# A change to a kernel

A Trainium2 kernel in Tile. Each change is traced through the code before it is run; then its result is given, and at the end why.

## The inputs

From the reference program:

~~~python
D_MODEL = 1024
BATCH = 1
SEQ = 512
DEPTH = 2
N_META = 16
N_MIXERS = 2
EXPAND = 2
D_INNER = EXPAND * D_MODEL
RMS_EPS = 1e-6
N_RWKV_LAYERS = (DEPTH + 1) // 2
N_MLA_LAYERS = DEPTH // 2
RWKV_HEAD = 64
RWKV_HEADS = D_INNER // RWKV_HEAD
DECAY_LORA = 64
AAA_LORA = 64
RWKV_WIDTHS = (D_INNER, D_INNER, D_INNER, D_INNER, DECAY_LORA, AAA_LORA)
N_LERP = len(RWKV_WIDTHS)
RWKV_IN = sum(RWKV_WIDTHS)
GN_EPS = 64e-5
MLA_HEADS = 16
QK_NOPE = 128
QK_ROPE = 64
V_HEAD = 128
Q_LORA = 512
KV_LORA = 256
MLA_IN = Q_LORA + KV_LORA + QK_ROPE + D_INNER
ROPE_THETA = 10000.0
Q_BLOCK = 128
kernel_name = "hybrid_rwkv7_mla_meta_sandwich"
_drawn_inputs = setup_inputs
def setup_inputs(seed: int = 0) -> dict:
    key = jax.random.key(seed)
    ks = jax.random.split(key, 24)
    f32 = jnp.float32
    nrm = lambda k, shape, s: jax.random.normal(k, shape, f32) * s
    NR, NM = N_RWKV_LAYERS, N_MLA_LAYERS
    return {
        "x": nrm(ks[0], (BATCH, SEQ, D_MODEL), 1.0),
        "meta_tokens": nrm(ks[1], (N_META, D_MODEL), 1.0),
        "norm_pre": 1.0 + nrm(ks[2], (DEPTH, D_MODEL), 0.02),
        "norm_post": 1.0 + nrm(ks[3], (DEPTH, D_MODEL), 0.02),
        "rwkv_mu": jax.random.uniform(ks[4], (NR, N_LERP, D_MODEL), f32),
        "rwkv_w_in": nrm(ks[5], (NR, D_MODEL, RWKV_IN), D_MODEL ** -0.5),
        "rwkv_w0": -2.0 + nrm(ks[6], (NR, D_INNER), 0.5),
        "rwkv_w2": nrm(ks[7], (NR, DECAY_LORA, D_INNER), 0.5 * DECAY_LORA ** -0.5),
        "rwkv_a0": nrm(ks[8], (NR, D_INNER), 0.1),
        "rwkv_a2": nrm(ks[9], (NR, AAA_LORA, D_INNER), 0.5 * AAA_LORA ** -0.5),
        "rwkv_k_k": 0.85 + nrm(ks[10], (NR, D_INNER), 0.05),
        "rwkv_k_a": 1.0 + nrm(ks[11], (NR, D_INNER), 0.05),
        "rwkv_r_k": nrm(ks[12], (NR, D_INNER), 0.1),
        "rwkv_ln_w": 1.0 + nrm(ks[13], (NR, D_INNER), 0.02),
        "rwkv_ln_b": nrm(ks[14], (NR, D_INNER), 0.02),
        "rwkv_w_out": nrm(ks[15], (NR, D_INNER, D_MODEL), D_INNER ** -0.5),
        "mla_w_in": nrm(ks[16], (NM, D_MODEL, MLA_IN), D_MODEL ** -0.5),
        "mla_q_norm": 1.0 + nrm(ks[17], (NM, Q_LORA), 0.02),
        "mla_w_q_up": nrm(ks[18], (NM, Q_LORA, MLA_HEADS * (QK_NOPE + QK_ROPE)), Q_LORA ** -0.5),
        "mla_kv_norm": 1.0 + nrm(ks[19], (NM, KV_LORA), 0.02),
        "mla_w_kv_up": nrm(ks[20], (NM, KV_LORA, MLA_HEADS * (QK_NOPE + V_HEAD)), KV_LORA ** -0.5),
        "mla_w_out": nrm(ks[21], (NM, D_INNER, D_MODEL), D_INNER ** -0.5),
    }
def setup_inputs(seed=0):
    import zlib
    import numpy as np
    out = dict(_drawn_inputs(seed))
    spreads = {}
    factors = {'rwkv_k_k': 3.247,
     'rwkv_ln_w': 2.969,
     'mla_q_norm': 5.321,
     'mla_kv_norm': 3.479,
     'rwkv_ln_b': 3.634}
    for name, (base, spread) in spreads.items():
        noise = np.random.default_rng([zlib.crc32(name.encode()), seed]).standard_normal(out[name].shape)
        drawn = base * np.exp(spread * noise) if base else spread * noise
        out[name] = __import__('jax').numpy.asarray(drawn.astype(out[name].dtype))
    for name, factor in factors.items():
        out[name] = (out[name] * factor).astype(out[name].dtype)
    return out
~~~

## The kernel

This version passes the check below. Parts that the changes do not touch are left out, as marked.

~~~python
from contextlib import ExitStack
import concourse.bass as bass
import concourse.tile as tile
from concourse import mybir
F32 = mybir.dt.float32
F32R = mybir.dt.float32r
F16 = mybir.dt.float16
AF = mybir.ActivationFunctionType
ALU = mybir.AluOpType
PSUM = bass.MemoryType.PSUM
D = 1024
# ... lines 12 to 17 stand in the diff
RMS_EPS = 1e-6
GN_EPS = 64e-5
KAPPA = 0.6065306597126334
class Par:
    off = {}
# ... lines 23 to 34 left out
class Places:
    prior = {}
    def __init__(self, pool, bufs):
        self.pool, self.bufs, self.rings = pool, bufs, {}
    def tile(self, shape, dt, name, tag=None):
        t = self.pool.tile(list(shape), dt, name=name, tag=tag or name)
        ring = self.rings.setdefault(tag or name, [])
        if len(ring) >= self.bufs:
            Places.prior[t.tensor.name] = ring[-self.bufs]
        ring.append(t.tensor.name)
        return t
class K:
# ... lines 47 to 52 left out
    def pool(self, name, bufs, space=None, ctx=None):
        kw = {} if space is None else {"space": space}
        return Places((ctx or self.ctx).enter_context(self.tc.tile_pool(name=name, bufs=bufs, **kw)), bufs)
    def consts(self):
        nc = self.nc
# ... lines 58 to 64 stand in the diff
        for i, (name, x) in enumerate((("eps_gn", GN_EPS), ("one", 1.0), ("eps_rms", RMS_EPS))):
            t = scalars[:, i : i + 1]
            setattr(self, name, t)
            nc.gpsimd.memset(t, x)
    def load(self, nc):
        nc.sync.dma_start(self.par, self.a["par"])
        yield
        nc.sync.dma_start(self.ident, self.a["cst"][:, 0:128])
# ... lines 73 to 77 left out
        nc.vector.tensor_copy(self.bones, self.center)
        nc.vector.scalar_tensor_tensor(self.center, self.center, -1.0 / 64, self.ident, ALU.mult, ALU.add)
# ... lines 80 to 83 left out
    def split(self, hi, lo, x):
        nc = self.nc
        nc.scalar.activation(hi, x, AF.Copy)
        nc.vector.tensor_tensor(lo, x, hi, ALU.subtract)
# ... lines 88 to 90 left out
        self.flow, self.name = flow, name
# ... lines 92 to 95 left out
class Flow:
    TICK, BUSY = 10.24 / 3, 3060
# ... lines 98 to 100 left out
    def __init__(self, nc):
# ... lines 102 to 107 left out
        self.ring, self.before, self.closed, self.read = {}, {}, {}, {}
# ... lines 109 to 113 left out
        self.part, self.port = {}, (0.0, 0.0)
        self.cut = {}
    def psum(self, pool, shape, name, tag, bufs):
        t = pool.tile(list(shape), F32, name=name, tag=tag)
        r = self.ring.setdefault(tag, [])
        if len(r) >= bufs:
            self.before[t.tensor.name] = r[len(r) - bufs]
        r.append(t.tensor.name)
        return t
    def note(self, eng, method, args, kw):
        aps = [x for x in list(args) + list(kw.values()) if isinstance(x, bass.AP)]
        if not aps:
            self.step.append(Op(eng, (method, args, kw), 1.3, set(), set(), set(), set()))
# ... lines 127 to 129 left out
        outs = {k for x in (out, kw.get("accum_out")) if x is not None for k in self.keys(x)}
# ... lines 131 to 148 left out
    def later(self, stage):
        self.waiting.append(stage)
    def takers(self):
        while True:
# ... lines 153 to 155 left out
            yield from self.waiting.pop(0)
    def keys(self, x):
        name = x.tensor.name
        cut = self.cut.get(name)
# ... lines 160 to 164 left out
    def event(self, key):
        self.step[-1].events.append(key) if self.step else self.events.add(key)
    def last(self, t):
        self.step[-1].closes.append(t.tensor.name)
    def until(self, *keys):
        return lambda: all(k in self.events for k in keys)
# ... lines 171 to 214 left out
        elif op.eng in self.TAIL and op.part != self.part.get(op.eng, 0):
# ... lines 216 to 236 left out
    def issue(self, step, i, t):
        op = step.pop(i)
        eng = getattr(self.real, op.eng)
        for method, args, kw in op.calls:
            getattr(eng, method)(*args, **kw)
        if op.eng == "tensor":
            for run, fill, cols in op.cost:
# ... lines 244 to 251 left out
                part = 1.0 if i == j else (j * self.TICK - self.fill) / run
# ... lines 253 to 297 left out
    def run(self, stages):
        stages = [[g, None, None] for g in stages]
        while True:
            best, known = None, len(self.events)
            for i, s in enumerate(stages):
                if s[0] is None and s[1] is None:
                    continue
                if s[1] is None:
                    if s[2] is not None and not s[2]():
# ... lines 307 to 309 left out
                    while True:
                        c = next(s[0], self)
                        if c is self:
                            s[0] = None
                            break
                        if c is not None and not c():
# ... lines 316 to 320 left out
                    if s[1] is None:
                        continue
                for j in range(len(s[1])):
                    t = self.start(s[1], j)
                    if t is None:
# ... lines 326 to 328 left out
                    if best is None or t < best[0] - (self.SLACK if i > best[1] else -self.SLACK):
                        best = (t, i, j)
            if best is None and len(self.events) > known:
                continue
            if best is None:
                assert all(s[0] is None and s[1] is None for s in stages), [
# ... lines 335 to 342 left out
class Op:
    def __init__(self, eng, call, cost, outs, ins, reads, banks):
        self.eng, self.calls, self.cost, self.outs, self.ins, self.reads, self.banks = eng, [call], cost, outs, ins, reads, banks
        self.events, self.closes = [], []
        self.part, self.shares = 0, False
        self.wide = False
# ... lines 349 to 355 stand in the diff
        self.g, self.feed = g, feed
        self.nc = self.flow = flow
        for n, m in (("v", NP), ("c", NP), ("a", NP), ("yr", NP)):
            setattr(g, "d_" + n, [g.dp((128, T), n) for _ in range(m)])
# ... lines 360 to 362 left out
        self.l = {n: g.pool(f"b{n}", n, ctx=cx) for n in (1, 2, 3, 4)}
        self.st = {}
        nc = g.nc
        self.masks = m = self.l[1].tile([128, 10, 64], F16, name="masks", tag="masks")
# ... lines 367 to 372 stand in the diff
        return self.flow.psum(self.g.banks[tag], (128, cols), self.g.nm(tag), tag, bufs)
    def one(self):
        return self.psum("pw", 512, 4)
# ... lines 376 to 391 stand in the diff
        yield self.flow.until("x")
        yield from self.g.load(nc)
        for i in range(2):
            raw = self.tl(1, (128, 320), ("Mb", "Qb")[i])
# ... lines 396 to 401 left out
        self.flow.cut[self.bank.tensor.name] = 128
        self.flow.cut[self.outs.tensor.name] = 256
        self.flow.warm = self.bank[:, 256:512], m[:, 0:128], m[:, 128:384]
    def norm(self):
        g, nc, a, tl = self.g, self.nc, self.g.a, self.tl
        wide = []
        for bufs, tag, n in ((2, "SV", 2), (2, "KBt", 2), (3, "MR", 2), (1, "KB", 2), (3, "ALR", 3), (3, "ALR", 3), (1, "vx", 1), (1, "M", 1)):
            t = tl(bufs, (128, 576 * n if n > 1 else T + 1), tag)
            wide += [t[:, 576 * i : 576 * i + T + 1] for i in range(n)]
        xs, self.u = [], []
        for k in range(KT):
            self.u.append(wide[2 * k][:, 0 : T + 1])
            xs.append(wide[2 * k + 1][:, 0:T])
# ... lines 415 to 421 left out
        part = [tl(1, (128, T), "P"), tl(1, (128, T), "gx")]
        nc.scalar.preload_act_table_set(EXP_LN)
        for k in range(KT):
            if k < 2:
                nc.scalar.activation(part[k], xs[k], AF.Square)
            else:
                sq = tl(1, (128, T), ("c", "a")[k % 2])
                nc.scalar.activation(sq, xs[k], AF.Square)
                yield
                (nc.gpsimd if k in (3, 5) else nc.vector).tensor_tensor(part[k % 2], part[k % 2], sq, ALU.add)
            yield
        out = self.two()
        for i in range(2):
            for (q, v), (b, e) in zip(out, HALVES):
                nc.tensor.matmul(v, g.ones, part[i][:, b:e], start=(i == 0), stop=(i == 1))
            yield
        rstd = tl(1, (128, T), "ysq")
        for (q, v), (b, e) in zip(out, HALVES):
            nc.scalar.activation(rstd[:, b:e], v, AF.Ln, bias=g.eps_rms, scale=1.0 / D)
            nc.last(q)
        nc.scalar.activation(rstd, rstd, AF.Exp, scale=-0.5)
        yield
        nc.event("norm")
        for k in range(KT):
# ... lines 446 to 448 left out
            nc.gpsimd.tensor_tensor(self.dx[k], u[:, :T], u[:, 1:], ALU.subtract)
# ... lines 450 to 454 left out
    def place(self):
        tl, R = self.tl, F32R
        wide = []
        for bufs, tag, n in ((2, "SV", 2), (2, "KBt", 2), (3, "MR", 2), (3, "MR", 2), (3, "ALR", 3), (2, "Qd", 2), (2, "Qd", 2)):
            t = tl(bufs, (128, 576 * n), tag, R)
# ... lines 460 to 463 left out
    def lerps(self, lane):
        g, nc, tl = self.g, self.nc, self.tl
# ... lines 466 to 493 left out
        nc.event(("lerps", lane))
# ... lines 495 to 509 left out
    def gemm(self):
        o, flow = self.order(), self.flow
        yield self.flow.until(("x", 2, 0))
        yield from self.multiply(o[:3], ("pg", "pw", "pw"))
        for n, x in enumerate(o[3:]):
            kind, j = x
            early = kind == "lora" or n % 2 and (kind == "v" or kind == "g" and ("within", NP - 1, 1) in flow.events and (j < 10 or ("finish", NP - 1) in flow.events))
            yield from self.multiply([x], ("pw" if early else "pg",))
# ... lines 518 to 521 left out
    def multiply(self, group, where):
        g, nc, flow = self.g, self.nc, self.flow
        outs = []
        for w in where:
            outs.append(self.two(w))
        X = {"v": 2, "k": 1, "r": 0, "g": 3}
        for i in range(2):
            for kk in range(4):
                k = 4 * i + kk
                for (kind, j), out in zip(group, outs):
# ... lines 532 to 534 left out
                    whi, wlo = (t[:, kk * 128 : kk * 128 + 128] for t in self.feed.W[((kind, j), i)])
                    for h, (b, e) in enumerate(HALVES):
# ... lines 537 to 540 left out
                        if kk == 3 and h:
# ... lines 542 to 545 left out
    def evacuate(self, dst, out, f=AF.Copy, **kw):
        nc = self.nc
        for (q, v), (b, e) in zip(out, HALVES):
            nc.scalar.activation(dst[:, b:e], v, f, **kw)
            nc.last(q)
    def out_v(self, j, out):
        o = self.tl(1, (128, T), "gx")
        self.evacuate(o, out)
        self.nc.sync.dma_start(self.g.d_v[j], o)
        self.nc.event(("v", j))
        yield
    def out_k(self, p, out):
        if p >= 2:
            yield self.flow.until(("prepare", p - 2))
        o = self.st.setdefault(p, {})["k"] = self.tl(2, (128, T), "k")
# ... lines 561 to 567 stand in the diff
    def out_lora(self, c, out):
        nc, tl = self.nc, self.tl
        full = tl(1, (128, T), "P")
        self.evacuate(full, out, AF.Tanh if c == 4 else AF.Copy)
        yield
        hi = tl(2, (128, T), "o", F32R)
        nc.scalar.activation(hi, full, AF.Copy)
        st = self.lora[c]
        nc.vector.tensor_copy(st[H0], hi[H0])
        nc.vector.tensor_tensor(st[H1], full[H1], hi[H1], ALU.subtract)
        nc.event(("lora", c))
        yield
# ... lines 580 to 589 stand in the diff
            nc.sync.dma_start(t, g.a["w2a2"][j])
            return t
        raw = read(lane)
        yield flow.until(("lora", 4), ("lora", 5), ("lerps", 0), ("lerps", 1))
        for j in range(lane, NP, 2):
            whi, wlo = (tl(1, (128, 256), t, F32R) for t in names[1:3])
            nc.scalar.activation(whi, raw, AF.Copy)
            nc.vector.tensor_tensor(wlo, raw, whi, ALU.subtract)
# ... lines 598 to 601 left out
            for i, (c, name) in enumerate(((4, "w0"), (5, "a0"))):
                out = self.two()
                ws = slice(i * 128, (i + 1) * 128)
# ... lines 605 to 610 left out
                if i == 0:
                    o = tl(2, (128, T), "o")
                    nc.vector.tensor_tensor_scan(o, self.rmask, s, 0.0, ALU.mult, ALU.add)
# ... lines 614 to 616 left out
        if lane:
# ... lines 618 to 634 left out
    def out_g(self, p, out):
        g, nc, tl = self.g, self.nc, self.tl
        if p < 8:
            x, s = (g.xrp.tile([128, T], F32, name=g.nm("gx"), tag=f"x{z}{p}") for z in "hl")
        else:
            x = tl(1, (128, T), ("sq", "inv")[p % 2])
        self.evacuate(x, out)
        yield
        if p >= 8:
            yield self.flow.until(("gate", p - 2) if p >= 10 else ("sides", NP - 1), ("prepare", NP - 1))
            s = tl(1, (128, T), ("vx", "KB")[p % 2])
        nc.scalar.activation(s, x, AF.Exp, scale=-1.0)
        yield
        nc.scalar.activation(s, s, AF.Ln, bias=g.one)
        yield
        nc.scalar.activation(s, s, AF.Exp, scale=-1.0)
        (nc.gpsimd if p < 8 else nc.vector).tensor_tensor(s, s, x, ALU.mult)
        self.later.append((p, s))
        nc.event(("silu", p))
        yield
    def gate(self):
        g, nc, tl = self.g, self.nc, self.tl
        ys = []
        yield self.flow.until(("prepare", NP - 1))
        for p in range(NP):
            for i in range(len(ys) + p, min(p + 2, NP)):
                yield self.flow.until(("finish", i))
                ys.append(tl(2, (128, T), "k"))
# ... lines 663 to 677 left out
            nc.vector.tensor_tensor(l, y, h, ALU.subtract)
# ... lines 679 to 695 left out
            for t, d in zip(self.place_y(p), g.d_y):
                nc.sync.dma_start(t.bitcast(F32), d[p])
            nc.event(("Y", p))
            yield
    def prepare(self):
# ... lines 701 to 719 stand in the diff
            yield
            nc.scalar.activation(inv, inv, AF.Ln)
            nc.scalar.activation(inv, inv, AF.Exp, scale=-0.5)
# ... lines 723 to 739 stand in the diff
            yield
            nc.vector.tensor_tensor(tmp, k, tmp, ALU.mult)
            yield
            kk = inv
            nc.vector.scalar_tensor_tensor(kk, k, g.p("k_k", p), inv, ALU.mult, ALU.mult)
            if p >= 1:
                yield self.flow.until(("sides", p - 1), ("products", p - 1))
            if p == 2:
                yield self.flow.until(("v", NP - 1))
# ... lines 749 to 781 stand in the diff
            nc.event(("prepare", p))
            yield
    def within(self):
        for p in range(NP):
# ... lines 786 to 790 left out
            yield from self.products(p)
            self.nc.event(("products", p))
            yield
    def sides(self):
        for p in range(NP):
# ... lines 796 to 800 left out
            yield from self.side(p)
    def blocks(self):
        nc = self.nc
        yield self.flow.until(("lerps", 0))
        for n in ("Mb", "Qb"):
            t = self.l[1].tile([128, 9, 128], F16, name=n, tag=n)
# ... lines 807 to 810 left out
        self.Lb = self.tl(1, (128, 9, 128), "Lb", F16)
        nc.gpsimd.memset(self.Lb, 0.0)
        yield
        self.X = [self.tl(1, (128, 9, 128), f"X{lv}", F16) for lv in range(2)]
        self.X += [self.tl(2, (128, 9, 128), "o", F16) for _ in range(2)]
        for lv in range(4):
            nc.gpsimd.memset(self.X[lv], 0.0)
            for hs in (H0, H1):
                nc.vector.tensor_copy(self.X[lv][hs, :, hs], bc(self.id16[hs], 9))
                yield
        self.Xs = self.l[1].tile([128, 9, 32], F16, name="Xs", tag="Xs")
        self.Qd, self.Sd = [], [self.tl(1, (128, 128), f"Sd{i}") for i in range(4)]
        for t in self.Sd:
            self.flow.cut[t.tensor.name] = 64
            nc.gpsimd.memset(t, 0.0)
        yield
    def invert(self, lane):
        flow = self.flow
        if lane == 0:
            yield from self.blocks()
            for n in ("Tm", "Mh", "Q"):
                setattr(self, n, self.tl(1, (128, 9, 64), n, F16))
            for t in (self.Tm, self.Mh, self.Q):
                flow.cut[t.tensor.name] = CUT * 64
            for t in (self.Mb, self.Qb, self.Lb, *self.X):
                flow.cut[t.tensor.name] = CUT * 128
            flow.cut[self.Xs.tensor.name] = CUT * 32
# ... lines 838 to 844 stand in the diff
        s = self.st[p]
        KB, ALR, vx = s["KB"], s["ALR"], s["vx"]
        mI, mS = self.mI, self.mS
# ... lines 848 to 930 stand in the diff
        yield
    def inverse(self, p, lane):
        nc = self.nc
        c0, c1 = ((0, CUT), (CUT, 9))[lane]
        nn = c1 - c0
        M = self.st[p]["M"][:, c0:c1]
        Mb, Qb, Lb, Mh, Tm, Q = (t[:, c0:c1] for t in (self.Mb, self.Qb, self.Lb, self.Mh, self.Tm, self.Q))
        nc.scalar.activation(Mh, M, AF.Copy)
        yield
        for hs in (H0, H1):
            nc.gpsimd.tensor_tensor(Lb[hs, :, hs], M[hs], Mh[hs], ALU.subtract)
            nc.vector.tensor_tensor(Mb[hs, :, hs], Mh[hs], bc(self.id16[hs], nn), ALU.add)
            yield
        for hs in (H0, H1):
            nc.vector.tensor_tensor(Qb[hs, :, hs], Mb[hs, :, hs], bc(self.mQ[hs], nn), ALU.mult)
        yield
        def product(rhs, *lhs, n=64):
            q = self.one()
            qv = q[:, 0 : nn * n].rearrange("p (c t) -> p c t", t=n)
            for ci in range(nn):
                for i, l in enumerate(lhs):
                    nc.tensor.matmul(qv[:, ci, :], l[:, ci, :], rhs(ci), start=(i == 0), stop=(i == len(lhs) - 1))
            return q, qv
        def half(v, b, i):
            return v.rearrange("p (c o b) -> p c o b", o=2, b=b)[:, :, i, :]
        flat = lambda t: t.rearrange("p c t -> p (c t)")
        I = self.id16
        q, v = product(lambda ci: I, Mb)
        nc.vector.tensor_tensor(Tm, v, bc(self.mL[0], nn), ALU.mult)
        nc.last(q)
        yield
        for lv in range(1, 6):
            b = 1 << lv
            x = self.Xs[:, c0:c1]
            x4 = x.rearrange("p c (g b) -> p c g b", b=b)
            m = half(self.mL[lv], b, 0)
            q, v = product(lambda ci: half(Tm[:, ci, :], b, 0), Mb, n=32)
            nc.vector.tensor_tensor(x4, v.rearrange("p c (g b) -> p c g b", b=b),
                                    m.unsqueeze(1).to_broadcast([128, nn, 32 // b, b]), ALU.mult)
            nc.last(q)
            if lv < 5:
                X = self.X[lv - 1][:, c0:c1]
                for hs in (H0, H1):
                    nc.scalar.activation(X[hs, :, hs].rearrange("p c (g o b) -> p c g o b", o=2, b=b)[:, :, :, 0, :], x4[hs], AF.Copy)
            yield
            q, v = product(lambda ci: x[:, ci, :], Qb, n=32)
            nc.scalar.activation(half(flat(Tm), b, 0), v.rearrange("p c (g b) -> p (c g) b", b=b), AF.Copy)
# ... lines 978 to 981 left out
            q, v = product(lambda ci: half(Qb[:, ci, :], b, 1), X)
            nc.scalar.activation(half(flat(Qb), b, 1), v.rearrange("p c (g b) -> p (c g) b", b=b), AF.Copy)
# ... lines 984 to 987 left out
        q, v = product(lambda ci: Tm[:, ci, :], Mb, Lb)
        yield
        for hs in (H0, H1):
            nc.scalar.activation(Tb[hs, :, hs], Tm[hs], AF.Copy)
        for hs in (H0, H1):
            nc.vector.tensor_tensor(Eb[hs, :, hs], bc(self.id16[hs], nn), v[hs], ALU.subtract)
        nc.last(q)
        yield
        q, v = product(lambda ci: I, Tb)
# ... lines 997 to 999 left out
        if p >= 2:
            yield self.flow.until(("recur", p - 2) if lane else ("chunk", p - 2, CUT - 1))
        if p == 1:
            yield self.flow.until(("v", NP - 1))
        if p < 2 and p == len(self.Qd):
            t = self.tl(2, (128, 9, 128), "Qd")
            self.flow.cut[t.tensor.name] = CUT * 128
            self.Qd.append(t)
            for hs, other in ((H0, H1), (H1, H0)):
                nc.gpsimd.memset(t[hs, :, other], 0.0)
            yield
        Qd = self.st[p]["Qd"] = self.Qd[p % 2]
        q, v = product(lambda ci: Q[:, ci, :], Eb)
        for hs in (H0, H1):
            nc.vector.scalar_tensor_tensor(Qd[hs, c0:c1, hs], v[hs], -1.0, Q[hs], ALU.mult, ALU.subtract)
        nc.last(q)
        nc.event(("within", p, lane))
        yield
    def chunk(self, p, ci, x, xs, y):
# ... lines 1019 to 1026 stand in the diff
            return x[(H0, H1)[h], h * 64 : h * 64 + 64]
        state = lambda i: self.Sd[(0, 1, 0, 1, 2, 3, 2, 3)[i - 1]]
        nc.tensor.matmul(x, flat(ALR[:, ci, 0:2]), flat(SV[:, ci]), start=True, stop=True)
        nc.vector.tensor_copy(xs[H0], own(x, 0))
        nc.scalar.activation(xs[H1], own(x, 1), AF.Copy)
        yield
        u = x[:, 0:64]
        nc.tensor.matmul(u, s["Qd"][:, ci, :], xs, start=True, stop=True)
        nc.scalar.activation(SV[H0, ci, 0, :], u[H0], AF.Copy)
        nc.vector.tensor_copy(SV[H1, ci, 1, :], u[H1])
        yield
        Sd = state(ci) if ci else None
        if ci < 8:
            nc.tensor.matmul(x, KBt[:, ci, :], flat(SV[:, ci]), start=True, stop=True)
            for hs, h in heads:
                if ci:
                    nc.vector.scalar_tensor_tensor(SV[hs, ci + 1, h, :], Sd[hs, hs], PC[hs], own(x, h), ALU.mult, ALU.add)
                else:
                    nc.vector.tensor_copy(SV[hs, 1, h, :], own(x, h))
# ... lines 1046 to 1052 stand in the diff
        nc, tl, flow = self.nc, self.tl, self.flow
        for p in range(NP):
            if lane == 0:
                yield flow.until(("within", p, 0), ("sides", p), ("v", NP - 1))
                if p >= 2:
                    yield flow.until(("finish", p - 2))
                self.st[p]["Y"] = tl(2, (128, T), "Y")
            else:
                yield flow.until(("chunk", p, CUT - 1), ("within", p, 1))
# ... lines 1062 to 1073 stand in the diff
                if ci == 8:
                    nc.event(("recur", p))
                yield
    def finish(self):
        g, nc, tl = self.g, self.nc, self.tl
        for p in range(NP):
            yield self.flow.until(("prepare", p))
            yield self.flow.until(("recur", p))
            Y = self.st[p]["Y"]
            sq = tl(1, (128, T), "ysq")
# ... lines 1084 to 1093 stand in the diff
            yield
            nc.scalar.activation(rs, rs, AF.Exp, scale=-0.5)
            yield
            nc.vector.scalar_tensor_tensor(Y, Y, g.p("ln_w", p), rs, ALU.mult, ALU.mult)
            yield
            nc.vector.scalar_tensor_tensor(Y, Y, g.p("ln_b", p), bv, ALU.add, ALU.add)
            nc.sync.dma_start(g.d_yr[p], Y)
            nc.event(("finish", p))
            del self.st[p]
# ... lines 1103 to 1115 left out
CUT = 4
EXP_LN = "natural_log_exp_and_others"
EXP_TANH = "exp_and_others"
class Feed:
    def __init__(self, g, flow, ctx):
        self.g, self.nc, self.flow = g, flow, flow
# ... lines 1122 to 1126 left out
    def add(self, key, src, slots, base=0):
# ... lines 1128 to 1131 left out
        self.units[z].append((key, src, n, self.held.get(n)))
        self.held[n] = key
    def load(self, z):
        nc, flow, units = self.nc, self.flow, self.units[z]
# ... lines 1136 to 1139 left out
        for u, src, _, _ in units:
            place = self.spare.get(u)
            if place is None:
# ... lines 1143 to 1150 left out
            raw = self.raw[u] = raw()[:, 0 : src.shape[1]]
            nc.sync.dma_start(raw, src)
# ... lines 1153 to 1157 left out
    def split(self, z):
        nc, flow = self.nc, self.flow
        for u, _, n, before in self.units[z]:
# ... lines 1161 to 1166 left out
            hi, lo = (self.pools[n].tile([128, 512], F32R, name=self.g.nm("w"), tag=f"w{z}{n}")[:, 0 : raw.shape[1]] for z in "hl")
# ... lines 1168 to 1173 left out
class Layer1:
# ... lines 1175 to 1183 left out
    def switch(self, cx):
        g, nc, flow = self.g, self.nc, self.flow
        yield flow.until("gemm0", "gated", "finished")
        cx.close()
        cp = g.pool("cc", 1)
# ... lines 1189 to 1206 left out
        self.m, self.u, self.sums = {}, {}, {}
# ... lines 1208 to 1274 left out
        nc, flow = self.nc, self.flow
        ks = list(ks)
        for n, k, item, qs in self.runs(group, ks, run):
# ... lines 1278 to 1295 left out
    def gemm(self):
        g, nc, flow = self.g, self.nc, self.flow
# ... lines 1298 to 1306 left out
        flow.warm = None
# ... lines 1308 to 1354 left out
        O = self.O
# ... lines 1356 to 1369 left out
    def out_o(self, j, out):
# ... lines 1371 to 1379 left out
        else:
            sq = self.tp.tile([128, T], F32, name=self.g.nm("sq"), tag=f"sq{j % 2}")
# ... lines 1382 to 1385 left out
    def out_half(self, j, h, out):
# ... lines 1387 to 1391 left out
        sq = self.tp.tile([128, HT], F32, name=self.g.nm("sqh"), tag=f"sqh{j}{h}")
        nc.scalar.activation(sq, v, AF.Square)
        self.sums[j, h] = sq
# ... lines 1395 to 1403 left out
    def chain(self, h):
        g, nc, flow = self.g, self.nc, self.flow
# ... lines 1406 to 1415 left out
        nc.scalar.activation(rs, rs, AF.Exp, scale=-0.5)
        yield
        q = self.bank("py")
        for j in range(KT):
# ... lines 1420 to 1423 left out
            sq = self.tp.tile([128, HT], F32, name=g.nm("sqn"), tag=f"sqn{h}{j % 2}")
# ... lines 1425 to 1431 left out
        nc.scalar.activation(rs, rs, AF.Exp, scale=-0.5)
        yield
        for j in range(KT):
# ... lines 1435 to 1439 left out
            hi, lo = (t[:, b:e] for t in self.u[j])
# ... lines 1441 to 1448 left out
    def latent_kv(self):
        g, nc, flow = self.g, self.nc, self.flow
        yield flow.until("latents")
        raw, sq = [self.sg(8 + j) for j in range(2)], [self.sg(2 + j) for j in range(2)]
# ... lines 1453 to 1460 left out
        qs = [self.bank("pc"), self.bank("py")]
# ... lines 1462 to 1469 left out
        nc.scalar.activation(rs, rs, AF.Exp, scale=-0.5)
        yield
        for j in range(2):
            x = raw[j]
            nc.vector.scalar_tensor_tensor(x, x, g.p("kv_norm", j), rs, ALU.mult, ALU.mult)
            hi, lo = self.ckv[j] = self.xr(4 + j)
# ... lines 1476 to 1484 left out
    def rope_k(self):
        g, nc, flow = self.g, self.nc, self.flow
# ... lines 1487 to 1500 left out
        hi, lo = self.krope = self.xr(6)
# ... lines 1502 to 1505 left out
    def latent_q(self):
        g, nc, flow = self.g, self.nc, self.flow
        raw, sq = [], []
# ... lines 1509 to 1532 left out
        for j in range(4):
            x = raw[j][:, NM:]
            nc.vector.scalar_tensor_tensor(x, x, g.p("q_norm", j), rs[:, NM:], ALU.mult, ALU.mult)
            hi, lo = self.cq[j] = self.xr(j)
# ... lines 1537 to 1542 left out
    def head_wv(self, t):
        nc, flow = self.nc, self.flow
# ... lines 1545 to 1548 left out
        V = self.V[t] = [x.rearrange("p (k c) -> p k c", c=256) for x in self.pair("V", 1024)]
        for kts in ((1, 2), (3, 4), (0,)):
            q = self.bank()
            for i, kt in enumerate(kts):
                t0 = 0 if kt == 0 else NM + 128 * (kt - 1)
# ... lines 1554 to 1563 left out
            if kts[0]:
                v = q.rearrange("p (k c) -> p k c", c=256)
                hi, lo = (x[:, kts[0] - 1 : kts[0] + 1, :] for x in V)
            else:
                v, v0 = q[0:NM, 0:256], self.V0[t % 2]
                hi, lo = v0[0:NM], v0[32 : 32 + NM]
# ... lines 1570 to 1576 left out
        nc, flow = self.nc, self.flow
# ... lines 1578 to 1590 left out
    def head_qn(self, h):
        nc, flow = self.nc, self.flow
# ... lines 1593 to 1597 left out
        hi, lo = self.q[h] = self.pair("q", 512)
# ... lines 1599 to 1604 left out
        nc, flow = self.nc, self.flow
# ... lines 1606 to 1616 left out
        nc, flow = self.nc, self.flow
# ... lines 1618 to 1638 left out
        nc, flow = self.nc, self.flow
# ... lines 1640 to 1648 left out
        nc, flow = self.nc, self.flow
# ... lines 1650 to 1659 left out
    def scores(self):
        g, nc, flow = self.g, self.nc, self.flow
        self.P = {}
        for h in range(NP):
# ... lines 1664 to 1667 left out
            for i in (3, 2, 1, 0):
# ... lines 1669 to 1671 left out
                qs = slice(128 * i, 128 * i + 128)
# ... lines 1673 to 1692 left out
                p = self.P[h, i] = self.hp.tile([128, n], F32, name=g.nm("P"), tag=f"P{i}{z}")
# ... lines 1694 to 1700 left out
    def values(self):
        g, nc, flow = self.g, self.nc, self.flow
        for h in range(NP):
            vc = slice(128 * (h % 2), 128 * (h % 2) + 128)
            PT = {}
            for kt in (4, 3, 2, 1, 0):
# ... lines 1707 to 1717 left out
                if kt:
                    hi, lo = PT[kt] = [self.hp.tile([128, n], F32R, name=self.g.nm("PT"), tag=f"PT{z}{kt}") for z in "hl"]
                else:
                    p0 = self.P0
                    hi, lo = p0[0:NM], p0[64 : 64 + NM]
# ... lines 1723 to 1728 left out
            V = self.V[h // 2]
            o = self.bank("pc")
            for kt in range(1, 5):
                cs = slice(128 * (kt - 1), 512)
# ... lines 1733 to 1744 left out
    def parts(self):
        g, nc, flow = self.g, self.nc, self.flow
        for h in range(NP):
# ... lines 1748 to 1752 left out
            lo = g.xrp.tile([128, 512], F32R, name=g.nm("O"), tag=f"x{z}{k}")
# ... lines 1754 to 1762 left out
        g, nc, flow = self.g, self.nc, self.flow
# ... lines 1764 to 1773 left out
    def out_p(self, j, q):
        g, nc, flow = self.g, self.nc, self.flow
        yield flow.until("parts")
        m = self.m[j] = self.sg(j)[:, 0:512]
        nc.scalar.activation(m, q, AF.Copy, scale=g.p("norm_post1", j))
# ... lines 1779 to 1782 left out
        else:
            sq = self.qk.tile([128, 512], F32, name=g.nm("sq"), tag="kh")
# ... lines 1785 to 1788 left out
    def out_p_half(self, h, q):
        g, nc = self.g, self.nc
        v, ts = q[:, 0:256], slice(256 * h, 256 * h + 256)
        if h == 0:
            self.m[7] = self.sg(7)[:, 0:512]
        sq = self.sums[8, h] = self.qk.tile([128, 256], F32, name=g.nm("sq"), tag="kl")
# ... lines 1795 to 1801 left out
    def closing(self, h):
        g, nc, flow = self.g, self.nc, self.flow
        yield flow.until(("last", h), "recall")
        ts = slice(256 * h, 256 * h + 256)
# ... lines 1806 to 1811 left out
        nc.scalar.activation(rs, rs, AF.Exp, scale=-0.5)
# ... lines 1813 to 1835 left out
        flow = Flow(g.nc)
# ... lines 1837 to 1868 left out
def trig():
# ... lines 1870 to 1872 left out
    inv = np.exp(f(-math.log(10000.0)) * np.arange(32, dtype=f) / f(32))
# ... lines 1874 to 1876 left out
def prep(inputs):
# ... lines 1878 to 1891 left out
    src = {"norm_pre0": f("norm_pre")[0], "norm_pre1": f("norm_pre")[1], "norm_post0": f("norm_post")[0],
# ... lines 1893 to 1935 left out
~~~

## The check

Each version is built for the chip and then run in the instruction-level simulator with its race detector on. The run must end, and the outputs must be finite and agree with the reference within bounds. A version can fail by a data race, a semaphore race, a deadlock, NaN or inf, wrong values, a read of memory that it has not written, or a refusal by the build. The simulator fills memory that was never written with NaN and refuses most reads of bytes that still belong to an earlier tile. Tile gives a tile its slot at its first write; tiles of one tag take their slots in the order in which the code first writes them, while other ready work may be reordered; a deadlock over slots is found when the kernel is built. The race detector takes semaphore waits and drains, with what follows from them, as order. Queue order serves between TensorE's matmuls and transposes, except in the row-tile case below; on another engine it does not order a compute instruction's write after an earlier compute instruction's read, whatever the distance. It also counts as data races, when nothing orders them, two engines on one PSUM bank and 32-partition quadrant, reads included; two matmuls from different row tiles of one tiling mode into one bank and quadrant; and two Pool instructions in which different Q7 cores both read or both write the same 16 partitions, the cores being counted from each operand's start partition. A wait on an engine's compute instruction covers its earlier compute instructions. Most reads of SBUF or PSUM bytes last written under another tensor's name are refused, padding included.

## Change 1, to the kernel above

~~~diff
--- before.py
+++ after.py
@@ -12,6 +12,7 @@
 DI = 2048
 T = 528
 NM = 16
+TP = 576
 KT = 8
 NP = 16
 HT = 264
@@ -58,7 +59,7 @@
         cp = self.cp = self.pool("consts", 1)
         self.par = cp.tile([128, Par.n], F32, name="par")
         self.ones, self.ident, self.center = (cp.tile([128, 128], F32, name=n) for n in ("ones", "ident", "center"))
-        self.bones = cp.tile([128, 128], F32R, name="bones")
+        self.bones = cp.tile([128, 128], F32, name="bones")
         self.omka = cp.tile([128, NP], F32, name="omka")
         nc.gpsimd.memset(self.ones, 1.0)
         scalars = cp.tile([128, 3], F32, name="scalars")
@@ -349,7 +350,7 @@
 def bc(m, n):
     return m.unsqueeze(1).to_broadcast([m.shape[0], n, m.shape[1]])
 def chunks(t):
-    return t[:, NM:T].rearrange("p (c t) -> p c t", t=64), t[:, 0:NM]
+    return t.rearrange("p (c t) -> p c t", t=64)
 H0, H1 = slice(0, 64), slice(64, 128)
 class Layer0:
     def __init__(self, g, cx, flow, feed):
@@ -367,6 +368,8 @@
         self.mI, self.mS = m[:, 0, :], m[:, 1, :]
         self.mL = [m[:, 2 + i, :] for i in range(6)]
         self.mQ, self.id16 = m[:, 8, :], m[:, 9, :]
+        for tag, bufs in (("sq", 1), ("inv", 1), ("c", 1), ("a", 1), ("vx", 1), ("r", 2), ("r", 2)):
+            nc.gpsimd.memset(self.tl(bufs, (128, TP), tag)[:, T:TP], 0.0)
     def tl(self, bufs, shape, tag, dt=F32):
         return self.l[bufs].tile(list(shape), dt, name=self.g.nm(tag), tag=tag)
     def psum(self, tag, cols, bufs):
@@ -376,16 +379,10 @@
     def two(self, tag="pw"):
         qs = [self.psum(tag, 512, 4 if tag == "pw" else 2) for _ in HALVES]
         return [(q, q[:, 0:HT]) for q in qs]
-    def headsum(self, x, high, low, eng):
-        nc = self.nc
-        hi, lo = self.tl(1, (128, T), high, F32R), self.tl(1, (128, T), low, F32R)
-        nc.scalar.activation(hi, x, AF.Copy)
-        eng.tensor_tensor(lo, x, hi, ALU.subtract)
-        yield
+    def headsum(self, x):
         out = [(q, v, slice(b, e)) for (q, v), (b, e) in zip(self.two(), HALVES)]
-        for part in (hi, lo):
-            for q, v, ts in out:
-                nc.tensor.matmul(v, self.g.bones, part[:, ts], start=part is hi, stop=part is lo)
+        for q, v, ts in out:
+            self.nc.tensor.matmul(v, self.g.bones, x[:, ts], start=True, stop=True)
         return out
     def tables(self):
         nc = self.nc
@@ -561,7 +558,7 @@
         self.evacuate(o, out)
         yield
     def out_r(self, p, out):
-        o = self.st[p]["r"] = self.tl(2, (128, T), "r")
+        o = self.st[p]["r"] = self.tl(2, (128, TP), "r")
         self.evacuate(o, out)
         self.nc.event(("project", p))
         yield
@@ -580,10 +577,10 @@
     def decays(self, lane):
         g, nc, tl, flow = self.g, self.nc, self.tl, self.flow
         if lane == 0:
-            m = self.rmask = tl(1, (128, 9 * 64), "X0", F16)[:, 0:T]
-            nc.gpsimd.memset(m, 1.0)
-            nc.gpsimd.memset(m[:, 0:1], 0.0)
-            nc.gpsimd.memset(m[:, NM:T].rearrange("p (c t) -> p c t", t=64)[:, :, 0:1], 0.0)
+            w = tl(1, (128, TP), "X0", F16)
+            self.rmask = w[:, 0:T]
+            nc.gpsimd.memset(w, 1.0)
+            nc.gpsimd.memset(chunks(w)[:, :, 0:1], 0.0)
         names = (("Tm", "Q", "Lb", "P", "sq"), ("Mh", "c", "a", "KB", "inv"))[lane]
         def read(j):
             t = tl(1, (128, 256), names[0])
@@ -701,19 +698,21 @@
         g, nc, tl = self.g, self.nc, self.tl
         yield self.flow.until(("lerps", 0), ("lerps", 1), "decays2")
         for p in range(NP):
-            c = tl(1, (128, T), "c")
-            at = tl(1, (128, T), "a")
+            cz, az = tl(1, (128, TP), "c"), tl(1, (128, TP), "a")
+            c, at = cz[:, 0:T], az[:, 0:T]
             nc.sync.dma_start(c, g.d_c[p])
             nc.sync.dma_start(at, g.d_a[p])
             yield
             yield self.flow.until(("project", p))
             s = self.st[p]
-            k, r = s["k"], s["r"]
+            k, rz = s["k"], s["r"]
+            r = rz[:, 0:T]
             sq = tl(1, (128, T), "sq")
             nc.scalar.activation(sq, k, AF.Square, scale=g.p("k_k", p))
             yield
-            sums = yield from self.headsum(sq, "inv", "P", nc.gpsimd)
-            inv = tl(1, (128, T), "inv")
+            sums = self.headsum(sq)
+            iz = tl(1, (128, TP), "inv")
+            inv = iz[:, 0:T]
             for q, v, ts in sums:
                 nc.vector.tensor_scalar(inv[:, ts], v, 1e-24, None, ALU.max)
                 nc.last(q)
@@ -723,17 +722,15 @@
             yield
             P = tl(1, (128, 9, 65), "P")
             nc.gpsimd.memset(P[:, :, 0:1], 1.0)
-            cm, c0 = chunks(c)
-            nc.scalar.activation(P[:, 1:9, 1:65], cm, AF.Exp, scale=-KAPPA)
-            nc.scalar.activation(P[:, 0, 1 : NM + 1], c0, AF.Exp, scale=-KAPPA)
+            nc.scalar.activation(P[:, :, 1:65], chunks(cz), AF.Exp, scale=-KAPPA)
             yield
             IP = c
             nc.scalar.activation(IP, c, AF.Exp, scale=KAPPA)
-            PC = s["PC"] = tl(4, (128, 9), "PC")
-            nc.gpsimd.tensor_copy(PC[:, 0:1], P[:, 0, NM : NM + 1])
-            nc.gpsimd.tensor_copy(PC[:, 1:9].unsqueeze(2), P[:, 1:9, 64:65])
-            yield
-            tmp = tl(1, (128, T), "sq")
+            PC = s["PC"] = tl(4, (128, 8), "PC")
+            nc.gpsimd.tensor_copy(PC.unsqueeze(2), P[:, 0:8, 64:65])
+            yield
+            tz = tl(1, (128, TP), "sq")
+            tmp = tz[:, 0:T]
             nc.gpsimd.tensor_scalar(tmp, at, g.p("k_a", p), g.omka[:, p : p + 1], ALU.mult, ALU.add)
             yield
             nc.gpsimd.tensor_tensor(at, at, IP, ALU.mult)
@@ -749,33 +746,25 @@
             if p >= 3:
                 yield self.flow.until(("recur", p - 3))
             yield self.flow.until(("v", p))
-            vx = tl(1, (128, T), "vx")
-            nc.sync.dma_start(vx, g.d_v[p])
+            vx = tl(1, (128, TP), "vx")
+            nc.sync.dma_start(vx[:, 0:T], g.d_v[p])
             KB = s["KB"] = tl(1, (128, 9, 2, 64), "KB")
             ALR = s["ALR"] = tl(3, (128, 9, 3, 64), "ALR")
-            nc.gpsimd.memset(KB[:, 0, :, NM:64], 0.0)
-            nc.gpsimd.memset(ALR[:, 0, :, NM:64], 0.0)
-            yield
-            for x, y, s0 in ((tmp, IP, 1), (kk, at, 0)):
-                (xm, x0), (ym, y0) = chunks(x), chunks(y)
+            yield
+            for x, y, s0 in ((tz, cz, 1), (iz, az, 0)):
                 for hs, z in ((H0, s0), (H1, 1 - s0)):
-                    nc.vector.tensor_tensor(KB[hs, 1:9, z, :], xm[hs], ym[hs], ALU.mult)
-                    nc.gpsimd.tensor_tensor(KB[hs, 0, z, 0:NM], x0[hs], y0[hs], ALU.mult)
+                    nc.vector.tensor_tensor(KB[hs, :, z, :], chunks(x)[hs], chunks(y)[hs], ALU.mult)
                     yield
-            xm, x0 = chunks(kk)
             for hs, z, eng in ((H0, 0, nc.vector), (H1, 1, nc.gpsimd)):
-                eng.tensor_tensor(ALR[hs, 1:9, z, :], xm[hs], P[hs, 1:9, 0:64], ALU.mult)
-                nc.gpsimd.tensor_tensor(ALR[hs, 0, z, 0:NM], x0[hs], P[hs, 0, 0:NM], ALU.mult)
-                yield
-            xm, x0 = chunks(r)
-            nc.vector.tensor_tensor(ALR[:, 1:9, 2, :], xm, P[:, 1:9, 1:65], ALU.mult)
-            nc.gpsimd.tensor_tensor(ALR[:, 0, 2, 0:NM], x0, P[:, 0, 1 : NM + 1], ALU.mult)
+                eng.tensor_tensor(ALR[hs, :, z, :], chunks(iz)[hs], P[hs, :, 0:64], ALU.mult)
+                yield
+            nc.vector.tensor_tensor(ALR[:, :, 2, :], chunks(rz), P[:, :, 1:65], ALU.mult)
             yield
             s["vx"] = vx
             nc.vector.scalar_tensor_tensor(r, r, g.p("r_k", p), tmp, ALU.mult, ALU.mult)
             nc.event(("prepared", p))
             yield
-            for q, v, ts in (yield from self.headsum(r, "P", "inv", nc.gpsimd)):
+            for q, v, ts in self.headsum(r):
                 nc.vector.tensor_tensor(r[:, ts], v, vx[:, ts], ALU.mult)
                 nc.last(q)
             nc.sync.dma_start(g.d_b[p], r)
@@ -838,7 +827,7 @@
             flow.events.add("blocks")
         yield flow.until("blocks")
         for p in range(NP):
-            yield flow.until(("products", p))
+            yield flow.until(("M", p, lane == 1))
             yield from self.inverse(p, lane)
     def products(self, p):
         g, nc, tl = self.g, self.nc, self.tl
@@ -848,83 +837,66 @@
         MR = s["MR"] = tl(3, (128, 9, 2, 64), "MR")
         M = s["M"] = tl(1, (128, 9, 64), "M")
         self.flow.cut[M.tensor.name] = CUT * 64
-        nc.gpsimd.memset(MR[:, 0, :, NM:64], 0.0)
-        nc.gpsimd.memset(M[:, 0, NM:64], 0.0)
         flat = lambda t: t.rearrange("p s t -> p (s t)")
-        for c0 in (1, 5):
-            cs = slice(c0, c0 + 4)
+        for cs in (slice(0, CUT), slice(CUT, 8), slice(8, 9)):
+            n = cs.stop - cs.start
             qs = [self.one() for _ in range(2)]
-            qv = [q.rearrange("p (c s t) -> p c s t", c=4, t=64) for q in qs]
-            for j in range(4):
+            qv = [q[:, 0 : 128 * n].rearrange("p (c s t) -> p c s t", s=2, t=64) for q in qs]
+            for j in range(n):
                 for i, hs in enumerate((H0, H1)):
-                    nc.tensor.matmul(qv[i][:, j, :, :], flat(KB[hs, c0 + j]), ALR[hs, c0 + j, i : 3 : 2 - i, :], start=True, stop=True)
+                    nc.tensor.matmul(qv[i][:, j, :, :], flat(KB[hs, cs.start + j]), ALR[hs, cs.start + j, i : 3 : 2 - i, :], start=True, stop=True)
             yield
             for i in range(2):
-                for n, (dst, src, m) in enumerate(self.masked(i, M, MR, ALR, cs, qv[i])):
-                    nc.vector.tensor_tensor(dst, src, bc(m, 4), ALU.mult)
-                    if n == 2:
+                for k, (dst, src, m) in enumerate(self.masked(i, M, MR, ALR, cs, qv[i])):
+                    nc.vector.tensor_tensor(dst, src, bc(m, n), ALU.mult)
+                    if k == 2:
                         nc.last(qs[i])
+                    if k == 0 and i and cs.stop != 8:
+                        nc.event(("M", p, cs.stop > CUT))
                     yield
-        gm = []
-        for i, hs in enumerate((H0, H1)):
-            q = self.one()
-            gm.append((q, q[:, 0 : 2 * NM].rearrange("p (s t) -> p s t", t=NM)))
-            nc.tensor.matmul(gm[i][1], flat(KB[hs, 0]), ALR[hs, 0, i : 3 : 2 - i, 0:NM], start=True, stop=True)
-        yield
-        for i, (q, v) in enumerate(gm):
-            for dst, src, m in self.masked(i, M, MR, ALR, 0, v.unsqueeze(1), NM):
-                nc.vector.tensor_tensor(dst, src.rearrange("p c t -> p (c t)"), m[:, 0:NM], ALU.mult)
-            nc.last(q)
-        yield
-    def masked(self, i, M, MR, ALR, cs, qv, n=64):
+    def masked(self, i, M, MR, ALR, cs, qv):
         hs, other = ((H0, H1), (H1, H0))[i]
-        return ((M[hs, cs, 0:n], qv[hs, :, 0, :], self.mS[hs]), (MR[:, cs, i, 0:n], qv[:, :, 1, :], self.mI),
-                (ALR[other, cs, i, 0:n], qv[other, :, 0, :], self.mS[other]))
+        return ((M[hs, cs], qv[hs, :, 0, :], self.mS[hs]), (MR[:, cs, i], qv[:, :, 1, :], self.mI),
+                (ALR[other, cs, i], qv[other, :, 0, :], self.mS[other]))
     def side(self, p):
         g, nc, tl = self.g, self.nc, self.tl
         s = self.st[p]
         KB, vx = s["KB"], s["vx"]
         SV = s["SV"] = tl(2, (128, 9, 2, 64), "SV")
-        KBt = s["KBt"] = tl(2, (128, 9, 128), "KBt")
+        KBt = s["KBt"] = tl(2, (128, 8, 128), "KBt")
         nc.gpsimd.memset(SV[H0, 0, 0, :], 0.0)
         nc.gpsimd.memset(SV[H1, 0, 1, :], 0.0)
         def swap(out, t0):
             for hs, other in ((H0, H1), (H1, H0)):
                 nc.tensor.matmul(out[other], vx[hs, t0 : t0 + 64], g.center[hs, hs], start=True, stop=True)
         q = self.one()
-        swap(q[:, 0:64], 0)
-        nc.scalar.activation(SV[H0, 0, 1, :], q[H0, 0:64], AF.Copy)
-        nc.scalar.activation(SV[H1, 0, 0, :], q[H1, 0:64], AF.Copy)
-        nc.last(q)
-        yield
-        q = self.one()
         qv = q.rearrange("p (c t) -> p c t", t=64)
         for c in range(8):
-            swap(qv[:, c, :], NM + 64 * c)
+            swap(qv[:, c, :], 64 * c)
             if c % 4 == 3:
                 yield
-        nc.scalar.activation(SV[H0, 1:9, 1, :], qv[H0], AF.Copy)
-        yield
-        nc.scalar.activation(SV[H1, 1:9, 0, :], qv[H1], AF.Copy)
+        nc.scalar.activation(SV[H0, 0:8, 1, :], qv[H0], AF.Copy)
+        yield
+        nc.scalar.activation(SV[H1, 0:8, 0, :], qv[H1], AF.Copy)
+        nc.last(q)
+        yield
+        q = self.one()
+        swap(q[:, 0:64], 512)
+        nc.scalar.activation(SV[H0, 8, 1, :], q[H0, 0:64], AF.Copy)
+        nc.scalar.activation(SV[H1, 8, 0, :], q[H1, 0:64], AF.Copy)
         nc.last(q)
         yield self.flow.until(("products", p))
         PC = s["PC"]
         for c in (0, 4):
-            n = (slice(0, 5), slice(5, 9))[c // 4]
-            nc.gpsimd.tensor_tensor(KB[:, n], KB[:, n], PC[:, n].unsqueeze(2).unsqueeze(3).to_broadcast([128, n.stop - n.start, 2, 64]), ALU.mult)
-            yield
-            if c == 0:
-                q = self.one()
-                nc.tensor.transpose(q[:, 0:128], KB[:, 0].rearrange("p s t -> p (s t)"), g.ident)
-                nc.scalar.activation(KBt[:, 0, :], q[:, 0:128], AF.Copy)
-                nc.last(q)
-                yield
+            n = slice(c, c + 4)
+            nc.gpsimd.tensor_tensor(KB[:, n], KB[:, n], PC[:, n].unsqueeze(2).unsqueeze(3).to_broadcast([128, 4, 2, 64]), ALU.mult)
+            yield
             q = self.one()
             qv = q.rearrange("p (c t) -> p c t", t=128)
             for i in range(4):
-                nc.tensor.transpose(qv[:, i, :], KB[:, c + i + 1].rearrange("p s t -> p (s t)"), g.ident)
-            yield
-            nc.scalar.activation(KBt[:, c + 1 : c + 5, :], qv, AF.Copy)
+                nc.tensor.transpose(qv[:, i, :], KB[:, c + i].rearrange("p s t -> p (s t)"), g.ident)
+            yield
+            nc.scalar.activation(KBt[:, n, :], qv, AF.Copy)
             nc.last(q)
             yield
         nc.event(("sides", p))
@@ -1019,8 +991,8 @@
         nc = self.nc
         s = self.st[p]
         ALR, SV, KBt, MR = (s[x] for x in ("ALR", "SV", "KBt", "MR"))
-        PC = s["PC"][:, ci : ci + 1]
-        n = NM if ci == 0 else 64
+        PC = s["PC"][:, ci : ci + 1] if ci < 8 else None
+        n = 64 if ci < 8 else NM
         heads = ((H0, 0), (H1, 1))
         flat = lambda t: t.rearrange("p s t -> p (s t)")
         def own(x, h):
@@ -1046,7 +1018,7 @@
             for hs, h in heads:
                 nc.gpsimd.tensor_copy(state(ci + 1)[hs, hs], SV[hs, ci + 1, h, :])
         if ci:
-            nc.tensor.matmul(y, Sd, ALR[:, ci, 2, :].unsqueeze(1).to_broadcast([128, 2, 64]), start=True, stop=False)
+            nc.tensor.matmul(y, Sd, ALR[:, ci, 2, 0:n].unsqueeze(1).to_broadcast([128, 2, n]), start=True, stop=False)
         nc.tensor.matmul(y, flat(SV[:, ci]), MR[:, ci, :, 0:n], start=(ci == 0), stop=True)
         nc.event(("chunk", p, ci))
     def recur(self, lane):
@@ -1062,12 +1034,11 @@
             Y = self.st[p]["Y"]
             x = self.bank[:, 128 * lane : 128 * lane + 128]
             out = self.outs[:, 256 * lane : 256 * lane + 256]
-            for cs in (((0,), (1,), (2, 3)), ((4, 5), (6, 7), (8,)))[lane]:
+            for cs in (((0, 1), (2, 3)), ((4, 5), (6, 7), (8,)))[lane]:
+                n = 64 if cs[0] < 8 else NM
                 for i, ci in enumerate(cs):
-                    n = 64 if ci else NM
                     yield from self.chunk(p, ci, x, tl(1, (128, 64), f"xs{lane}"), out[:, 128 * i : 128 * i + 2 * n])
-                m = len(cs) * n
-                t0 = NM + 64 * (cs[0] - 1) if ci else 0
+                m, t0 = len(cs) * n, 64 * cs[0]
                 v = out[:, 0 : 2 * m].rearrange("p (c s t) -> p c s t", s=2, t=n)
                 for h, hs in enumerate((H0, H1)):
                     nc.scalar.activation(Y[hs, t0 : t0 + m].rearrange("p (c t) -> p c t", t=n), v[hs, :, h, :], AF.Copy)
@@ -1084,10 +1055,10 @@
             nc.scalar.activation(sq, Y, AF.Square)
             yield
             rs = None
-            for q, v, ts in (yield from self.headsum(sq, "bvl", "gx", nc.gpsimd)):
+            for q, v, ts in self.headsum(sq):
                 if rs is None:
                     rs = tl(1, (128, T), "ysq")
-                    bv = tl(1, (128, T), "bvl")
+                    bv = tl(1, (128, T), "gx")
                     nc.sync.dma_start(bv, g.d_b[p])
                 nc.scalar.activation(rs[:, ts], v, AF.Ln, bias=g.eps_gn, scale=1.0 / 64)
                 nc.last(q)
~~~

### Trace

1. Hunks in order.
- `TP = 576`, which is 9 × 64.
- `bones` goes from F32R to F32.
- `chunks` views a whole 576-wide tile as 9 × 64.
- `__init__`: memsets of columns 528:576 on new tiles of tags sq, inv, c, a, vx, r, r.
- `headsum`: hi/lo split removed, one fp32 matmul per half; no longer a generator.
- `out_r`: tile "r" is 576 wide.
- `decays`: `rmask` resets at every 64th column.
- `prepare`: c, a, inv, sq, vx are 576 wide; `P`, `KB`, `ALR` are filled in all 9 chunks; `PC` is 8 wide; the `KB`/`ALR` memsets are gone; tags "P"/"inv" are no longer taken by `headsum`.
- `invert` waits on `("M", p, lane == 1)`.
- `products`: groups 0:4, 4:8, 8:9; memsets gone; new events.
- `side`: `KBt` has 8 chunks; `swap` at 64·c and at 512.
- `chunk`/`recur`: the short chunk is now ci = 8.
- `finish`: `bv` moves to tag "gx".

2. New layout. T = 528 = 8 × 64 + 16, so chunk 8 covers columns 512:576, and only 512:528 carry data. Every view through `chunks` reads columns 528:576. Who writes those columns, under which name?

3. The padding memsets. `nc.gpsimd.memset(self.tl(bufs, (128, TP), tag)[:, T:TP], 0.0)` calls `tl`, which makes a new tile named `self.g.nm(tag)`. The zeros belong to seven tiles that nothing else touches. GpSimd writing SBUF fp32 is legal. Column 528 in fp32 is bytes 2112:2304 of each row.

4. Trip p = 0 of `prepare`, tag "c". `cz = tl(1, (128, TP), "c")` is another new tile. Its writers are `nc.sync.dma_start(c, g.d_c[p])` with `c = cz[:, 0:T]`, and later `nc.scalar.activation(IP, c, AF.Exp, scale=KAPPA)`, also 0:528. The read is `nc.scalar.activation(P[:, :, 1:65], chunks(cz), AF.Exp, scale=-KAPPA)`, shape (128, 9, 64), which covers columns 0:576. Bytes 2112:2304 were never written under the name of `cz`. Tag "c" has one slot. The slot passes from the memset tile to `sq` in `norm` (width 528, bytes 0:2112), then to `whi` in `decays` lane 1 (width 256), then to `cz`. None of these writes past byte 2112, so the last writer of the padding is the memset tile. The check refuses most reads of bytes last written under another tensor's name, padding included. This read happens on every schedule, at p = 0.

5. Does a printed line hand the bytes over to the new name? `Places.prior` records the earlier tile in the slot, but its users are left out. No printed line writes `cz[:, T:TP]`. The question stays closed against the change.

6. The same pattern in the other tiles.
- `tz`: written through `tmp = tz[:, 0:T]`, read by `chunks(x)[hs]` in the `KB` product.
- `iz`: written per half `inv[:, ts]`, read through `chunks(iz)`.
- `az`: DMA and multiply on 0:528, read through `chunks(y)`.
- `rz`: `evacuate(o, out)` writes `dst[:, b:e]` over `HALVES`, two halves of HT = 264, so up to 528; `chunks(rz)` reads to 576.
- `vx`: DMA into `vx[:, 0:T]`; `swap(q[:, 0:64], 512)` reads `vx[hs, 512:576]`.
All six are foreign reads, and all follow step 4's read in program order.

7. A further read: `nc.sync.dma_start(g.d_b[p], r)` uses `r = rz[:, 0:T]`, which matches the width of the earlier code. Closed.

8. Could the build stop earlier, over space? Growth per slot is 192 bytes for at most seven slots. Tags "c", "a", "P", "gx", "ysq" are taken in `norm`. Tag "bvl" goes away and `KBt` is sized by larger tiles of its tag. The total cannot be formed; the growth is small.

9. Operands of `headsum`. `g.bones` F32 as the stationary operand and `x[:, ts]` F32 as the moving one, N = 264 ≤ 512, one bank per half from `two()`. `start=True, stop=True` makes each its own group. `norm` has the fp32 form with `g.ones`, and the matmul loads fp32 weights itself. `tensor_copy(self.bones, self.center)` is now F32 to F32. Legal.

10. Slot order for the memset tiles. Each has a single write and no reader, so it releases at once. Tag "r" has two slots and gets two memsets. The memsets are the first writes of their tags and wait on nothing, so no cycle starts here.

11. Slot order in `prepare`. `sq` is read by the matmuls and then replaced by `tz` in tag "sq"; the matmuls come first in code. `iz` no longer waits for a hi tile. The second `headsum` takes no "P"/"inv" tile, which removes waits on slots; the `r` in-place write after the matmul read is ordered by Tile's tracking of that tile.

12. Events. Group 0:4, i = 1, k = 0: `cs.stop` = 4 ≠ 8, event `("M", p, False)`, after `M[H0, 0:4]` and `M[H1, 0:4]` are written. Group 4:8 emits none. Group 8:9 emits `("M", p, True)`. Lane 0 reads `M[:, 0:4]`, lane 1 reads `M[:, 4:9]`. Both keys are emitted and match `lane == 1`. The waits at the head of `within` and `sides` are left out, so reuse of the "M" slot cannot be checked in full.

13. `products` shapes. n = 4: `q[:, 0:512]` as (4, 2, 64). n = 1: `q[:, 0:128]`. H0 and H1 row tiles write `qs[0]` and `qs[1]`, separate banks. `M`, `MR` and the masked `ALR` are written in all 9 chunks at full width, which replaces the removed memsets.

14. `side`. In `swap` the two row tiles write opposite partition halves, so different quadrants. `KBt[:, n, :]` covers 0:8 and `chunk` reads it only under `if ci < 8`. `PC` is read only for ci < 8. In bounds.

15. `recur`. Lane 0: (0, 1), t0 = 0, m = 128; (2, 3), t0 = 128. Lane 1 ends with (8,): n = 16, t0 = 512, `Y[hs, 512:528]`, `y = out[:, 0:32]`; the broadcast (128, 2, 16) and `MR[:, 8, :, 0:16]` give 32 columns. `rmask` resets at 0, 64, …, 512, matching the chunks.

16. `finish`. `bv` in tag "gx" shares with `out_v` tiles, all finished before `("v", NP - 1)` lets `recur` start, and formerly with the lo tile of the same stage. Other users in left-out lines cannot be seen.

17. Weighing. The chunk arithmetic, banks and events are consistent, and no printed line gives a build refusal or a cycle. The certain fault is the read of padding zeroed under another tile's name. It should be met first at `activation(P[:, :, 1:65], chunks(cz), …)` for p = 0, bytes 2112:2304 of slot "c". The run is forecast to be refused there.

Verdict before the run: it reads memory that it has not written, or goes out of bounds (chance of passing: 5 in 100).

### Result

The version read memory that it had not written, or went out of bounds.

~~~text
RuntimeError: Attempt to read data for sbuf tensor c_662_2473 (id: 431) accessed memory that's potentially conflicting with
  - c_131_240 (line 41, 
~~~

## Trying a fix

Step 4 found this fault: c_662_2473 is likely the first `cz`, read whole through `chunks`, while 528:576 was not written under its name. c_131_240 is an earlier "c" tile, made at line 41. Each of step 6's tiles needs its own zeros; the `__init__` memsets supply none.

~~~diff
--- before.py
+++ after.py
@@ -369,6 +369,4 @@
         self.mL = [m[:, 2 + i, :] for i in range(6)]
         self.mQ, self.id16 = m[:, 8, :], m[:, 9, :]
-        for tag, bufs in (("sq", 1), ("inv", 1), ("c", 1), ("a", 1), ("vx", 1), ("r", 2), ("r", 2)):
-            nc.gpsimd.memset(self.tl(bufs, (128, TP), tag)[:, T:TP], 0.0)
     def tl(self, bufs, shape, tag, dt=F32):
         return self.l[bufs].tile(list(shape), dt, name=self.g.nm(tag), tag=tag)
@@ -560,4 +558,5 @@
     def out_r(self, p, out):
         o = self.st[p]["r"] = self.tl(2, (128, TP), "r")
+        self.nc.gpsimd.memset(o[:, T:TP], 0.0)
         self.evacuate(o, out)
         self.nc.event(("project", p))
@@ -701,4 +700,6 @@
             cz, az = tl(1, (128, TP), "c"), tl(1, (128, TP), "a")
             c, at = cz[:, 0:T], az[:, 0:T]
+            nc.gpsimd.memset(cz[:, T:TP], 0.0)
+            nc.gpsimd.memset(az[:, T:TP], 0.0)
             nc.sync.dma_start(c, g.d_c[p])
             nc.sync.dma_start(at, g.d_a[p])
@@ -714,4 +715,5 @@
             iz = tl(1, (128, TP), "inv")
             inv = iz[:, 0:T]
+            nc.gpsimd.memset(iz[:, T:TP], 0.0)
             for q, v, ts in sums:
                 nc.vector.tensor_scalar(inv[:, ts], v, 1e-24, None, ALU.max)
@@ -732,4 +734,5 @@
             tz = tl(1, (128, TP), "sq")
             tmp = tz[:, 0:T]
+            nc.gpsimd.memset(tz[:, T:TP], 0.0)
             nc.gpsimd.tensor_scalar(tmp, at, g.p("k_a", p), g.omka[:, p : p + 1], ALU.mult, ALU.add)
             yield
@@ -749,4 +752,5 @@
             vx = tl(1, (128, TP), "vx")
             nc.sync.dma_start(vx[:, 0:T], g.d_v[p])
+            nc.gpsimd.memset(vx[:, T:TP], 0.0)
             KB = s["KB"] = tl(1, (128, 9, 2, 64), "KB")
             ALR = s["ALR"] = tl(3, (128, 9, 3, 64), "ALR")
~~~

Every tile read to column 576 now gets zeros in 528:576 under its own name, so the products there are finite and zero. Six 48-column memsets per trip are added and no space. The risks are slot order in left-out scheduling lines, since a Pool write may now come first in a slot, and a later fault that the first one hid, such as a race or wrong values. The printed layout is consistent, so a pass is likelier. Chance of passing: 74 in 100.

The patched version passed the check.

The run confirms that writing 528:576 under each reading tile's own name is enough, and that the new layout's values, events and slot order pass; the patched version was not run on a chip. The patch cures the fault. It gives up the zeroing done once in `__init__` for six 48-column memsets per trip, each tied to its tile's slot. No hunk was tested alone.

## Why change 1 failed

The deciding rule is the check's: most reads of bytes last written under another tensor's name are refused, padding included. Each `self.tl(...)` makes a new name, even on the same tag. Before the change `chunks` stopped at column `T`, so no view of these tiles reached the padding.

Harm on a chip is unclear (not run). The printed users of "c" stop at byte 2112, so those zeros could survive. Tag "vx" would likely lose at least one zero: `norm` takes a "vx" tile of `T + 1` = 529 columns for `u`, whose last column is padding column 528 and is read as data through `u[:, 1:]`.

The trace in hindsight. Step 4 decided it and holds. Step 2 is false in "Every view through `chunks` reads columns 528:576": in `decays`, `chunks(w)[:, :, 0:1]` is written, at columns 0, 64, …, 512 only. Step 3 is false in "Column 528 in fp32 is bytes 2112:2304": those bytes are columns 528:576, and column 528 alone is bytes 2112:2116. Step 6 is false in "All six": it lists five tiles, `tz`, `iz`, `az`, `rz` and `vx`. Step 8's 192 bytes is too much for tag "vx", which `norm` already sized at 529 columns, so it grows by 47 columns, 188 bytes before any rounding.

The first run did not reach step 6's further foreign reads; the patched version gives each of those tiles its own zeros. The first run settles step 5: `Places.prior` hands over no bytes. The pass settles for the patched version what steps 8 (space), 10 to 12 and 16 (slots and events) left open. Steps 5, 12 and 16 rested on left-out lines, as did step 6's `HALVES`.

To carry over. When a change widens a read over padding that is zeroed once, check that the memset targets the same tile object that is read; a new `tile()` call with the same tag has a new name and does not own those zeros.
